# A change to a kernel

A Trainium2 kernel in raw Bass. Each change is traced through the code before it is run; then its result is given, and at the end why.

## The inputs

From the reference program:

~~~python
D_MODEL = 1024
BATCH = 1
SEQ = 512
DEPTH = 4
DEC_BATCH = 8
DEC_SEQ = 1
PAST_LEN = 512
PAGE_SIZE = 128
N_MIXERS = 3
N_RET_LAYERS = (DEPTH + 2) // 3
N_POOL_LAYERS = (DEPTH + 1) // 3
N_DSA_LAYERS = DEPTH // 3
RET_HEADS = 4
RET_KEY_DIM = D_MODEL // RET_HEADS
RET_VAL_DIM = 2 * RET_KEY_DIM
RET_CHUNK = 128
RET_IN = 2 * RET_HEADS * RET_KEY_DIM + 2 * RET_HEADS * RET_VAL_DIM
POOL_WINDOWS = (2, 4, 8, 16)
POOL_GROUP_DIM = D_MODEL // len(POOL_WINDOWS)
POOL_HIST = max(POOL_WINDOWS) - 1
ATTN_HEADS = 8
ATTN_HEAD_DIM = D_MODEL // ATTN_HEADS
IDX_HEADS = 4
IDX_DIM = 64
IDX_SCALE = (IDX_HEADS ** -0.5) * (IDX_DIM ** -0.5)
TOPK_MAX = 256
DSA_Q_BLOCK = 16
DSA_IN = 3 * D_MODEL + IDX_HEADS * IDX_DIM + IDX_DIM + IDX_HEADS
FFN_DIM = -(-8 * D_MODEL // (3 * 256)) * 256
ROPE_THETA = 10000.0
LN_EPS = 1e-5
DEEPNORM_ALPHA = (2.0 * DEPTH) ** 0.25
DEEPNORM_BETA = (8.0 * DEPTH) ** -0.25
kernel_name = "hybrid_retention_pool_dsa_decoder_step"
def setup_inputs(seed: int = 0) -> dict:
    key = jax.random.key(seed)
    ks = jax.random.split(key, 24)
    n_pages = PAST_LEN // PAGE_SIZE
    n_used = DEC_BATCH * n_pages
    n_phys = n_used + (n_used + 3) // 4
    def nrm(k, shape, scale):
        return jax.random.normal(k, shape, F32) * scale
    hv = RET_HEADS * RET_VAL_DIM
    return {
        "x_prompt": nrm(ks[0], (BATCH, SEQ, D_MODEL), 1.0),
        "x_sample": nrm(ks[1], (DEC_BATCH, DEC_SEQ, D_MODEL), 1.0),
        "state_ret": nrm(ks[2], (N_RET_LAYERS, DEC_BATCH, RET_HEADS, RET_KEY_DIM, RET_VAL_DIM), 0.5),
        "state_pool": nrm(ks[3], (N_POOL_LAYERS, DEC_BATCH, POOL_HIST, D_MODEL), 1.0),
        "cache_k": nrm(ks[4], (N_DSA_LAYERS, n_phys, PAGE_SIZE, ATTN_HEADS, ATTN_HEAD_DIM), 1.0),
        "cache_v": nrm(ks[5], (N_DSA_LAYERS, n_phys, PAGE_SIZE, ATTN_HEADS, ATTN_HEAD_DIM), 1.0),
        "cache_kidx": nrm(ks[6], (N_DSA_LAYERS, n_phys, PAGE_SIZE, IDX_DIM), 1.0),
        "page_table": jax.random.permutation(ks[7], n_phys)[:n_used].reshape(DEC_BATCH, n_pages).astype(jnp.int32),
        "ret_w_in": nrm(ks[8], (N_RET_LAYERS, D_MODEL, RET_IN), D_MODEL ** -0.5),
        "ret_norm_g": 1.0 + nrm(ks[9], (N_RET_LAYERS, hv), 0.02),
        "ret_w_out": nrm(ks[10], (N_RET_LAYERS, hv, D_MODEL), hv ** -0.5 * DEEPNORM_BETA),
        "pool_w_grp": nrm(ks[11], (N_POOL_LAYERS, len(POOL_WINDOWS), POOL_GROUP_DIM, POOL_GROUP_DIM),
                          POOL_GROUP_DIM ** -0.5 * DEEPNORM_BETA),
        "pool_scale": 1.0 + nrm(ks[12], (N_POOL_LAYERS, D_MODEL), 0.02),
        "dsa_w_in": nrm(ks[13], (N_DSA_LAYERS, D_MODEL, DSA_IN), D_MODEL ** -0.5),
        "dsa_w_out": nrm(ks[14], (N_DSA_LAYERS, D_MODEL, D_MODEL), D_MODEL ** -0.5 * DEEPNORM_BETA),
        "ffn_w_in": nrm(ks[15], (DEPTH, D_MODEL, 2 * FFN_DIM), D_MODEL ** -0.5),
        "ffn_w_out": nrm(ks[16], (DEPTH, FFN_DIM, D_MODEL), FFN_DIM ** -0.5 * DEEPNORM_BETA),
        "ln_g": 1.0 + nrm(ks[17], (DEPTH, 2, D_MODEL), 0.02),
        "ln_b": nrm(ks[18], (DEPTH, 2, D_MODEL), 0.02),
    }
def setup_inputs(seed=0):
    import zlib
    import numpy as np
    out = dict(_drawn_inputs(seed))
    spreads = {}
    factors = {'ret_norm_g': 8.0, 'pool_scale': 8.0}
    for name, (base, spread) in spreads.items():
        noise = np.random.default_rng([zlib.crc32(name.encode()), seed]).standard_normal(out[name].shape)
        drawn = base * np.exp(spread * noise) if base else spread * noise
        out[name] = __import__('jax').numpy.asarray(drawn.astype(out[name].dtype))
    for name, factor in factors.items():
        out[name] = (out[name] * factor).astype(out[name].dtype)
    return out
~~~

## The kernel

This version passes the check below. Parts that the changes do not touch are left out, as marked.

~~~python
from contextlib import ExitStack
import numpy as np
import concourse.bass as bass
from concourse import mybir
P = 128
D = 1024
DC = D // P
SEQ = 512
NB = 8
T = SEQ + NB
HALF = T // 2
QT = SEQ // P
# ... lines 13 to 15 left out
RH, RK, RV = 4, 256, 512
KC, VC = RK // P, RV // P
WINDOWS = (2, 4, 8, 16)
HIST = 15
# ... lines 20 to 30 left out
ASCALE = float(AD) ** -0.5
# ... lines 32 to 40 left out
for _l, _kind in enumerate(("ret", "pool", "dsa", "ret")):
# ... lines 42 to 47 left out
    STAGES += [(f"norm{_l}a", 1, 0), (f"up{_l}a", FA // 2, 4), (f"down{_l}a", 1, 8),
               (f"up{_l}b", FB // 2, 4), (f"down{_l}b", 1, 8), (f"norm{_l}b", 1, 0)]
STAGES += [("end", 1, 0)]
RET = dict(
    raw_qk=4, raw_v=4, sil_g=4, qk_hi=2, kn_hi=4, v_hi=5, att_hi=4, st_sc=8, sf_cp=2, gate_hi=5,
    rope=8, qs=4, qk_lo=2, kn_lo=4, v_lo=5, att_m=4, att_lo=4, sg_n=4, s_new=16, o_bn=5, o_ag=5, o_n=5,
    gate_m=5, gate_lo=5, z_add=8, sn_cp=1,
    rs_e=5, rs_p=5, kt=2, vt=5, att=4, o_mm=4, vb=8, so_mm=4, sf_mm=2, ot=5,
    head_in=48, sf_out=16, st_in0=32, st_in1=32, st_in2=32, st_in3=32,
# ... lines 57 to 62 stand in the diff
                  w_hi=0, w_lo=0, mm=0, w_in0=0, w_in1=0, w_in2=0, w_in3=0),
    "ret": RET,
# ... lines 65 to 72 stand in the diff
    "q": dict(pick=96, bias=4, d_raw=8, rot=8, d_rope=24, q_hi=8, q_lo=8, qs_cp=8,
              qi_t=2, qi_c=2, qm=13, prodi=1, ki_w=1, wcol=1, kx_t=8, kx_c=8, kx_mm=8, rel=2,
              lw=1, sc_mm=1, sc_cp=2, base=4),
    "kv": dict(d_raw=4, rot=2, d_rope=6, qa_h=2, qa_l=2, k_hi=2, k_lo=2, ks_cp=4, kk_tp=2, vv_tp=2, kn_cp=4, vn_cp=4,
               vv_hi=2, vv_lo=2, kv_out=128, s_mm=8, s_sc=8, nmx=8, p_exp=8, p_rc=8, p_n=8, p_tp=8, p_hi=8, p_lo=8,
               pv=2, o_hi=2, o_lo=2),
    "past": dict(sp_pick=48, row=10, row_t=1, row_c=1, b64_mm=1, b64=2, qc=8, kmm=8, kr_v=8, pz=1, s64=1, pr=1,
                 sm=2, smx=2, sm_e=1, sm_n=2, pt_t=1, dg=1, pc=1, ov=1, om=1, oh=1, osum=2, o_hi=1, o_lo=1,
                 **{f"kp_in{b}": 32 for b in range(8)}),
# ... lines 82 to 93 stand in the diff
        return name[:-1] + "_" + name[-1]
    return name
RET_UNITS = []
# ... lines 97 to 103 left out
class Marks:
    def __init__(self, nc, ctx):
        names = sorted({n for per in PER.values() for n in per} - set(SHARED))
        self.sem = {n: ctx.enter_context(nc.semaphore(n)) for n in names}
        self.sem.update({n: self.sem[by] for n, by in SHARED.items()})
        self.first, self.unit0, self.where = {}, {}, {}
        count, unit = dict.fromkeys(names, 0), 0
        for stage, passes, units in STAGES:
# ... lines 112 to 120 left out
    def here(self, stage, i=0):
        per, first = self.per(stage), self.first[stage]
        def at(name, k):
            name = SHARED.get(name, name)
            return self.sem[name], i * per.get(name, 0) + (first[name] + k)
# ... lines 126 to 132 left out
    def next_unit(self, stage, i, k, ahead):
# ... lines 134 to 142 left out
        while k >= units and kind_of(stage) != "ret":
# ... lines 144 to 154 left out
def passes(eng, n, first=0):
    if first:
        yield 0
    if n > 1:
# ... lines 159 to 165 stand in the diff
    return "sums" + stage[3:]
LAG = 3
EARLY = 4
# ... lines 169 to 180 left out
def trunk(nc, A, O):
    with ExitStack() as ctx:
        marks = Marks(nc, ctx)
        S = marks.sem
        V, C, G, M = nc.vector, nc.scalar, nc.gpsimd, nc.tensor
# ... lines 186 to 188 left out
        x_h = sb("x_h", [P, DC, T], F32R)
        x_l = sb("x_l", [P, DC, T], F32R)
# ... lines 191 to 193 left out
        rr = sb("rr", [P, 13984], F32R)
        wf = sb("wf", [P, 11924])
        rtab = sb("rtab", [P, 2, T])
        ident = sb("ident", [P, P])
# ... lines 198 to 204 left out
        ps = ctx.enter_context(nc.psum_tensor("ps", [P, 8, 512], F32))
# ... lines 206 to 210 left out
        sq, ln_e = view(wf, 2080, 2, T), view(wf, 2080, DC, T)
# ... lines 212 to 221 left out
        def normed(t):
# ... lines 223 to 231 left out
        ve, rs, mhalf = tiny[:, 40:45], tiny[:, 45:50], tiny[:, 50:51]
        lve, lrs = tiny[:, 51:56], tiny[:, 56:61]
        hist, inv, tail = wf[:, 6240:7264], wf[:, 7264:7328], wf[:, 7328:8352]
# ... lines 235 to 240 stand in the diff
        pe_ = view(wf, 3624, 2, SEQ)
        dtab, itab = view(wf, 6240, 2, T), view(wf, 7280, 2, T)
        bias, sc = wf[:, 8320:9600], wf[:, 9600:10752]
# ... lines 244 to 246 left out
        qi_h, qi_l = view(rr, 8320, 2, T), view(rr, 9360, 2, T)
        ki_h, ki_l = rr[:, 10400:10920], rr[:, 10920:11440]
        q_h, q_l = view(rr, 0, AH, T), view(rr, AH * T, AH, T)
        qa_h, qa_l, ka_h, ka_l = (rr[:, 8320 + n * T:8840 + n * T] for n in range(4))
        va_h, va_l = view(rr, 10400, QT, P), view(rr, 10912, QT, P)
        p_h, p_l = view(rr, 11424, 2, SEQ), view(rr, 12448, 2, SEQ)
# ... lines 253 to 260 left out
        scs, rel = wf[0:NB, 7280:7793], wf[0:32, 7796:8309]
# ... lines 262 to 264 left out
        lw, fold, expand = dsx[0:32, 608:616], dsx[0:32, 616:624], dsx[0:NB, 624:688]
        wcol = dsx[0:32, 688:689]
        base_i, base_f, base = (dsx[0:NB, 692 + 4 * n:696 + 4 * n] for n in range(3))
        idx_u, row, part = (wf[0:NB, 4660 + P * n:4660 + P * (n + 1)] for n in range(3))
# ... lines 269 to 280 left out
        def weights(stage, i, k):
            layer = int("".join(ch for ch in stage if ch.isdigit()))
            kind = kind_of(stage)
            if kind == "ret":
                if k < 12:
                    w = A["ret_w_in"][layer // 3].rearrange("(c p) n -> p c n", p=P)
                    part, c = [(0, k), (1, k - 2), (2, k - 4), (3, k - 8)][(k >= 2) + (k >= 4) + (k >= 8)]
# ... lines 288 to 336 left out
        def split_hi(act, stage, i, k):
            n, m = slot_of(stage, i, k), columns(stage, i, k)
            if kind_of(stage) == "ret":
                turn = (marks.unit(stage, i, k) // 4 + 1) * 16
            else:
                turn = (i * (marks.where[stage][1] // 4) + ((marks.unit0[stage] + k) // 4 + 1)) * 16
# ... lines 343 to 356 left out
        def multiply(pe, stage, i, k, rhs_h, rhs_l, cs, part=None):
            n = slot_of(stage, i, k)
            part = part or range(cs)
# ... lines 360 to 462 left out
        def _(pool):
# ... lines 464 to 538 left out
            def pool_out(stage):
                at = marks.here(stage)
                pool.wait_ge(*at("tail_cp", 2))
                pool.dma_start(O[4][0, 0], tail[0:HIST, :]).then_inc(S["pl_out"], 16)
                pool.dma_start(O[5][0, :, HIST - 1], tail[HIST:HIST + NB, :]).then_inc(S["pl_out"], 16)
                pool.dma_start(O[5][0, :, 0:HIST - 1], A["state_pool"][0][:, 1:HIST]).then_inc(S["pl_out"], 16)
# ... lines 545 to 578 left out
            def index_pages(stage):
                at = marks.here(stage)
                pool.wait_ge(S["pages_in"], 16)
                pool.wait_ge(*at("x_lo", 0))
# ... lines 583 to 595 left out
                    gather(at, "cache_v", b, 1)
            def table_back(stage):
                pool.wait_ge(*marks.here("past" + stage[4:])("ov", 1))
# ... lines 599 to 605 stand in the diff
                        load_tables("idx2")
                elif kind_of(stage) == "pool":
                    pool_out(stage)
                elif kind_of(stage) == "idx":
                    index_pages(stage)
                    kidx_out(stage)
                elif kind_of(stage) == "kv":
                    kv_out(stage, n)
                elif kind_of(stage) == "past":
                    past(stage)
                elif kind_of(stage) == "proj":
                    table_back(stage)
                elif kind_of(stage) == "ret":
                    last = "start" if stage == "ret0" else f"norm{int(stage[3:]) - 1}b"
                    pool.wait_ge(*marks.here(last)("x_lo", DC))
                    ret(stage)
        @block.scalar
        def _(act):
            def x_hi(at, c, ready):
                act.wait_ge(*at(ready, (c + 1) * (2 if ready == "x_t" else 1)))
                C.activation(x_h[:, c, :], x[:, c, :], ACT.Copy).then_inc(S["x_hi"], 1)
            def start(stage):
                at = marks.here(stage)
                act.wait_ge(*at("x_in", 48))
                C.activation(ident_r[:], ident[:], ACT.Copy).then_inc(S["idr"], 1)
# ... lines 631 to 634 left out
            def ret(stage):
                at0 = marks.here(stage)
                act.wait_ge(*at0("x_lo", 0))
                act.wait_ge(*at0("x_hi", 0))
                C.activation(x[:], x[:], ACT.Copy, scale=ALPHA).then_inc(S["xs"], 1)
                def before_gates(i):
# ... lines 641 to 646 left out
                    def raw_qk(n):
                        if i:
                            act.wait_ge(*marks.here(stage, i - 1)("ot", n + 1))
                        C.activation(halves(raw[:, n]), acc[slot_of(stage, i, n) % 2], ACT.Copy,
                                     scale=1.0 if n < 2 else RK ** -0.5).then_inc(S["raw_qk"], 1)
# ... lines 652 to 659 left out
                    def kn_hi(t):
                        act.wait_ge(*at("kt", t // 2 + 1))
                        C.activation(kn_h[:, t], ps[:, 4 + t // 2, (t % 2) * RK:(t % 2 + 1) * RK], ACT.Copy,
                                     scale=hc(i, t, t + 1)).then_inc(S["kn_hi"], 1)
# ... lines 664 to 670 left out
                    def att_hi(t):
# ... lines 672 to 678 left out
                    def gate_hi(i, t):
# ... lines 680 to 687 left out
                    def tail(n):
# ... lines 689 to 744 left out
                    if i == RH - 1:
# ... lines 746 to 749 left out
                        gate_hi(i, 4)
                def project(i):
                    last = i == RH - 1
                    for k in range(12, 20):
                        if k == 19 and last:
# ... lines 755 to 758 left out
                        if 12 < k < 19 and last:
# ... lines 760 to 763 left out
            def square(at, at_z, m):
                act.wait_ge(*at_z("z_add", m + 1))
                if m >= 2:
                    act.wait_ge(*at("sum_q", m - 1))
# ... lines 768 to 783 stand in the diff
                    for m in range(2):
                        if g:
                            act.wait_ge(*at("z_add", 2 * g - 1 + m))
                        C.activation(halves(ysc[:, m]), acc[m], ACT.Copy, scale=headc[:, 2 * g + m:2 * g + m + 1]
                                     ).then_inc(S["y_sc"], 1)
# ... lines 789 to 794 left out
            def index(stage):
                at = marks.here(stage)
                for k in range(4):
# ... lines 798 to 801 left out
                    if k < 3:
                        act.wait_ge(*at("d_rope", 3 * k + 3))
                        C.activation(qi_h[:, k, :] if k < 2 else ki_h, d_f[:, k % 2], ACT.Copy).then_inc(S["d_hi"], 1)
                act.wait_ge(*at("wi_tp", 1))
                C.activation(wi, view(ps[:, 6], 0, QT, P)[:, :, P - IH:P], ACT.Copy, scale=ISCALE).then_inc(S["ki_cp"], 1)
                C.activation(wi_s[0:NB, :], ps[0:NB, 7, P - IH:P], ACT.Copy, scale=ISCALE).then_inc(S["ki_cp"], 1)
# ... lines 808 to 815 left out
            def queries(stage):
                at = marks.here(stage)
                def point(n):
# ... lines 819 to 824 left out
                    elif n == 3:
                        act.wait_ge(*at("ki_w", 1))
                        C.activation(wcol, ps[0:32, 6, 301:302], ACT.Copy, scale=float(D)).then_inc(S["wcol"], 1)
                        C.activation(rel[:, PAST:PAST + 1], ps[0:32, 6, 300:301], ACT.Relu, scale=float(D)
                                     ).then_inc(S["rel"], 1)
                    elif 4 <= n < 4 + NB:
                        b = n - 4
                        act.wait_ge(*at("kx_t", b + 1))
                        C.activation(kiT[0:ID, b % 2], ps[0:ID, 7, :], ACT.Copy).then_inc(S["kx_c"], 1)
                    elif n == 13:
                        act.wait_ge(*at("kx_mm", NB))
                        C.activation(rel[:, 0:PAST], ps[0:32, 6, :], ACT.Relu).then_inc(S["rel"], 1)
# ... lines 837 to 891 left out
            def past(stage):
# ... lines 893 to 897 left out
                C.activation(sm, sm, ACT.Exp, bias=smc[:, 1:2], scale=ASCALE, accum_out=smc[:, 2:3]).then_inc(S["sm_e"], 1)
# ... lines 899 to 926 left out
            def last_norm(stage, which):
# ... lines 928 to 932 left out
                for c in range(DC):
                    act.wait_ge(*at("ln_e", c + 1))
                    col = which * DC + c
                    C.activation(x[:, c, :], ln_e[:, c], ACT.Identity, scale=lncol[:, 0, col:col + 1],
                                 bias=lncol[:, 1, col:col + 1]).then_inc(S["x_n"], 1)
# ... lines 938 to 942 left out
            def norm(stage, which):
# ... lines 944 to 946 left out
                for c in range(DC):
                    act.wait_ge(*at("ln_e", c + 1))
                    col = which * DC + c
# ... lines 950 to 956 stand in the diff
                        affine(x).then_inc(S["x_n"], 1)
                        x_hi(at, c, "x_n")
            for stage, n, units in STAGES:
                kind = kind_of(stage)
# ... lines 961 to 973 left out
                elif kind == "past":
                    past(stage)
                elif kind in ("up_a", "up_b"):
# ... lines 977 to 990 stand in the diff
                                ).then_inc(S["x_lo"], 1)
            def start(stage):
                at = marks.here(stage)
                for name, head_start in HEAD_START.items():
                    dve.sem_inc(S[name], head_start)
                for c in range(DC):
# ... lines 997 to 999 left out
                    if c:
                        x_lo(at, c - 1)
                x_lo(at, DC - 1)
                for k in range(2):
                    split_lo(dve, *marks.next_unit(next(s for s, _, u in STAGES if u), 0, 0, k))
            def add_up(at, m):
# ... lines 1006 to 1011 left out
                V.tensor_tensor(sum_s, sum_s, x[:, m, :], ALU.add).then_inc(S["sum_s"], 1)
                dve.wait_ge(*at("sq", m + 1))
                dve.wait_ge(*at("sum_q", m))
                V.tensor_tensor(sum_q, sum_q, sq[:, m % 2], ALU.add).then_inc(S["sum_q"], 1)
            def ret(stage):
# ... lines 1017 to 1019 left out
                def before_gates(i):
                    at = marks.here(stage, i)
                    def rope(n):
# ... lines 1023 to 1028 left out
                        V.tensor_tensor(f, two, cos, ALU.mult).then_inc(S["rope"], 1)
                        dve.wait_ge(*at("rope", 4 * n + 1))
                        V.tensor_tensor(two, two, sin, ALU.mult).then_inc(S["rope"], 1)
                        dve.wait_ge(*at("rope", 4 * n + 2))
                        V.tensor_tensor(f[:, 0], f[:, 0], two[:, 1], ALU.subtract).then_inc(S["rope"], 1)
                        V.tensor_tensor(f[:, 1], f[:, 1], two[:, 0], ALU.add).then_inc(S["rope"], 1)
                    def qk_lo(n):
                        dve.wait_ge(*at("qk_hi", n + 1))
                        V.tensor_tensor(qk_l[:, 2 * n:2 * n + 2], (q_f, k_f)[n],
                                        qk_h[:, 2 * n:2 * n + 2].bitcast(F32), ALU.subtract).then_inc(S["qk_lo"], 1)
# ... lines 1039 to 1059 left out
                    def att_lo(t):
# ... lines 1061 to 1093 left out
                    def gate_lo(i, t):
# ... lines 1095 to 1107 left out
                    def tail(n):
# ... lines 1109 to 1138 left out
                            V.tensor_copy(own, new_q[:, :, j]).then_inc(S["qs"], 1)
# ... lines 1140 to 1207 left out
                def project(i):
                    last = i == RH - 1
                    for k in range(12, 20):
                        dve.wait_ge(*unit_mark("mm", stage, i, k))
                        V.tensor_tensor(halves(x[:, k - 12]), acc[slot_of(stage, i, k) % 2], halves(x[:, k - 12]), ALU.add
                                        ).then_inc(S["z_add"], 1)
                        if not (last and k == 19):
                            split_next(split_lo, dve, stage, i, k)
                        if last:
                            dve.wait_ge(*marks.here(stage, i)("z_add", k - 11))
# ... lines 1218 to 1221 left out
            def pooling(stage):
                at = marks.here(stage)
                done = [0]
                def win_op(wait, issue):
                    if wait:
                        dve.wait_ge(*at("win", wait))
                    issue().then_inc(S["win"], 1)
                    done[0] += 1
                def residual(g):
                    if g == 0:
                        dve.wait_ge(*at("pl_tail", 2))
                    split_next(split_lo, dve, stage, 0, g)
                    for m in range(2):
                        dve.wait_ge(*at("y_sc", 2 * g + m + 1))
                        V.scalar_tensor_tensor(x[:, 2 * g + m], x[:, 2 * g + m], ALPHA, ysc[:, m], ALU.mult, ALU.add
                                               ).then_inc(S["z_add"], 1)
                        dve.wait_ge(*at("z_add", 2 * g + m + 1))
                        add_up(at, 2 * g + m)
                dve.wait_ge(*at("pl_in", 48))
                dve.wait_ge(*at("x_n", 0))
# ... lines 1242 to 1261 stand in the diff
                        win_op(0, lambda: V.tensor_reduce(dd[:, c, SEQ:T], past[:, c, :, HIST - w + 1:HIST], AX.X, ALU.add))
                    n = done[0]
                    win_op(n, lambda: V.tensor_tensor(dd[:, :, 0:16], dd[:, :, 0:16], xs[:, :, 0:16], ALU.subtract))
                    win_op(0, lambda: V.tensor_tensor(dd[:, :, SEQ:T], dd[:, :, SEQ:T], xd, ALU.add))
                    n = done[0]
                    win_op(n, lambda: V.scalar_tensor_tensor(dd[:, :, SEQ:T], dd[:, :, SEQ:T], 1.0 / w, xd, ALU.mult,
                                                             ALU.subtract))
                    assert done[0] == POOL_OPS[g], done
                    dve.wait_ge(*at("d_hi", g + 1))
                    V.tensor_tensor(d_l[:, 2 * g:2 * g + 2], dd, d_h[:, 2 * g:2 * g + 2].bitcast(F32), ALU.subtract
                                    ).then_inc(S["d_lo"], 1)
                    if g:
                        residual(g - 1)
                residual(3)
            def d_rotate(at, k, tab, slot, to, bank=4):
                dve.wait_ge(*at("rot", k + 1))
                dve.wait_ge(*at("d_rope", 3 * k))
                V.tensor_tensor(halves(d_t), ps[:, bank:bank + 2, 0:HALF], halves(tab[:, 1]), ALU.mult).then_inc(S["d_rope"], 1)
                V.tensor_tensor(d_f[:, to], d_raw[:, slot], tab[:, 0], ALU.mult).then_inc(S["d_rope"], 1)
                dve.wait_ge(*at("d_rope", 3 * k + 2))
                V.tensor_tensor(d_f[:, to], d_f[:, to], d_t, ALU.add).then_inc(S["d_rope"], 1)
            def index(stage):
                at = marks.here(stage)
                dve.wait_ge(*at("tab_in", 80))
                for k in range(4):
                    split_next(split_lo, dve, stage, 0, k)
                    if k < 3:
# ... lines 1289 to 1292 left out
                        dve.wait_ge(*at("d_hi", k + 1))
                        hi, lo = (qi_h[:, k, :], qi_l[:, k, :]) if k < 2 else (ki_h, ki_l)
                        V.tensor_tensor(lo, d_f[:, k % 2], hi.bitcast(F32), ALU.subtract).then_inc(S["d_lo"], 1)
                dve.wait_ge(*at("ki_cp", 4))
                for n in range(12):
                    t, h = n // 4 + 1, n % 4
                    w, to, ev = (t + 1) * P, SC_AT[t], (t - 1) * 5 + h
# ... lines 1300 to 1303 left out
                    else:
                        dve.wait_ge(*at("sc", ev))
                        V.scalar_tensor_tensor(sc[:, to:to + w], rl[:, n % 2, 0:w], wi[:, t, h:h + 1], sc[:, to:to + w],
                                               ALU.mult, ALU.add).then_inc(S["sc"], 1)
# ... lines 1308 to 1344 left out
                        V.tensor_scalar(lw, fold, wcol, None, ALU.mult).then_inc(S["lw"], 1)
# ... lines 1346 to 1362 left out
            def attend(stage, n):
# ... lines 1364 to 1406 left out
                for g in range(2 * n):
# ... lines 1408 to 1423 left out
                    for t in range(QT):
                        w, m, to = (t + 1) * P, 4 * q + t, BIAS_AT[t]
# ... lines 1426 to 1429 left out
                        V.tensor_tensor_reduce(out=pe_[:, t % 2, 0:w], in0=ps[:, 4 + t, 0:w], in1=bias[:, to:to + w],
                                               scale=ASCALE, scalar=-3.0e38, op0=ALU.add, op1=ALU.max,
# ... lines 1432 to 1453 left out
            def past(stage):
# ... lines 1455 to 1498 left out
                V.tensor_tensor(o_l[:, :, SEQ:T], osum.rearrange("p b h -> p h b"), o_h[:, :, SEQ:T].bitcast(F32),
                                ALU.subtract).then_inc(S["o_lo"], 1)
# ... lines 1501 to 1505 left out
            def up(stage, n):
                for i in passes(dve, n):
                    at = marks.here(stage, i)
                    for q in range(2):
# ... lines 1510 to 1513 left out
                        V.tensor_tensor(halves(h_raw[:, q]), acc[1], halves(sil[:, q]), ALU.mult).then_inc(S["h_raw"], 1)
# ... lines 1515 to 1517 left out
                        V.tensor_tensor(h_l[:, at_m, :], h_raw[:, q:q + 1], h_h[:, at_m, :].bitcast(F32),
                                        ALU.subtract).then_inc(S["h_lo"], 1)
            def down(stage, kind):
                at = marks.here(stage)
                for k in range(8):
                    dve.wait_ge(*unit_mark("mm", stage, 0, k))
                    if kind == "down_b":
                        V.tensor_tensor(halves(x[:, k]), acc[k % 2], halves(x[:, k]), ALU.add).then_inc(S["z_add"], 1)
                    else:
                        V.scalar_tensor_tensor(halves(x[:, k]), halves(x[:, k]), ALPHA, acc[k % 2], ALU.mult, ALU.add
                                               ).then_inc(S["z_add"], 1)
                    if kind == "down_a" or k < 7:
                        split_next(split_lo, dve, stage, 0, k)
                    if kind != "down_a":
                        dve.wait_ge(*at("z_add", k + 1))
                        add_up(at, k)
            def norm(stage):
# ... lines 1535 to 1546 left out
                V.tensor_tensor(lve, lve, lve, ALU.mult).then_inc(S["ln_v"], 1)
                dve.wait_ge(*at("stat", 3))
                dve.wait_ge(*at("ln_v", 2))
                V.tensor_tensor(lve, square, lve, ALU.subtract).then_inc(S["ln_v"], 1)
                dve.wait_ge(*at("ln_v", 3))
                V.tensor_scalar(lve, lve, 0.0, EPS, ALU.max, ALU.add).then_inc(S["ln_v"], 1)
                dve.wait_ge(*at("ln_sd", 1))
                V.reciprocal(lrs, lve).then_inc(S["ln_rs"], 1)
                if last_unit(stage):
                    split_next(split_lo, dve, *last_unit(stage))
# ... lines 1557 to 1562 stand in the diff
                    end = marks.here("end")
                    for name in ("st_out0", "st_out1", "st_out2", "st_out3", "sf_out", "pl_out"):
                        dve.wait_ge(*end(name, 0))
                    for c in range(DC):
                        dve.wait_ge(*at("ln_d", c + 1))
                        V.tensor_tensor(halves(ln_e[:, c]), halves(ln_e[:, c]), ps[:, 6:8, 0:HALF], ALU.mult
                                        ).then_inc(S["ln_e"], 1)
# ... lines 1570 to 1577 left out
                    return
                for c in range(DC):
                    dve.wait_ge(*at("ln_d", c + 1))
                    V.tensor_tensor(halves(ln_e[:, c]), halves(ln_e[:, c]), ps[:, 6:8, 0:HALF], ALU.mult
# ... lines 1582 to 1590 stand in the diff
                    start(stage)
                elif kind == "ret":
                    ret(stage)
                elif kind == "pool":
# ... lines 1595 to 1600 left out
                    attend(stage, n)
                elif kind == "past":
                    past(stage)
                elif kind in ("up_a", "up_b"):
# ... lines 1605 to 1611 stand in the diff
            def turn(out, src, n):
                return M.transpose(out, src, ident[0:n, 0:n])
            def start(stage):
                at = marks.here(stage)
                pe.wait_ge(*at("x_in", 48))
                for c in range(DC):
                    if c >= 2:
                        pe.wait_ge(*at("x_t", 2 * c - 2))
                    for t in range(QT):
                        mm = turn(ps[:, 4 + c % 2, t * P:(t + 1) * P], xin[:, t, c * P:(c + 1) * P], P)
                    mm.then_inc(S["x_tp"], 1)
                    turn(ps[:, 6 + c % 2, 0:NB], xin_s[0:NB, c * P:(c + 1) * P], NB).then_inc(S["xs_tp"], 1)
            def ret(stage):
# ... lines 1625 to 1632 left out
                def unit(i, k):
# ... lines 1634 to 1636 left out
                    else:
                        pe.wait_ge(*marks.here(stage)("z_add", place - 1))
# ... lines 1639 to 1642 left out
                def project(i):
                    at = marks.here(stage, i)
                    for b, t in ((0, 3), (1, 5)):
                        pe.wait_ge(*at("gate_lo", t))
# ... lines 1647 to 1651 left out
                for i in range(RH):
# ... lines 1653 to 1729 left out
                    def tail(n):
# ... lines 1731 to 1803 left out
                        read_states(i, 3)
                        turn_outputs(i, 4, ("s_new", 2 * NB))
                        project(i)
# ... lines 1807 to 1822 stand in the diff
                    pe.wait_ge(*(at("y_sc", 2 * g) if g else at("z_add", 0)))
                    slot = slot_of(stage, 0, g) % 2
                    wh, wl = (w[:, slot, 0:512].rearrange("p (c n) -> p c n", c=2) for w in (w_h, w_l))
                    for m in range(2):
                        for b, cols in enumerate(prompt_halves()):
                            for c in range(2):
                                to = slice(m * P, (m + 1) * P)
                                mm = three(ps[:, 2 * m + b, 0:HALF], wh[:, c, to], wl[:, c, to],
                                           d_h[:, 2 * g + c, cols], d_l[:, 2 * g + c, cols], c == 0, c == 1)
                    mm.then_inc(S["mm"], 1)
            def rotate(at, k, m, slot, bank=4):
                for b, cols in enumerate(prompt_halves()):
                    mm = M.matmul(ps[:, bank + b, 0:HALF], m, d_raw[:, slot, cols], start=True, stop=True)
                mm.then_inc(S["rot"], 1)
            def index(stage):
                at = marks.here(stage)
                pe.wait_ge(*at("z_add", 0))
# ... lines 1840 to 1856 left out
                turn(ps[0:NB, 7, 384:448], d_f[0:ID, 0, SEQ:T], ID).then_inc(S["wi_tp"], 1)
                pe.wait_ge(*at("d_lo", 3))
# ... lines 1859 to 2042 left out
            def norm(stage, before):
                at = marks.here(stage)
                held = stage not in ("norm0b", "norm3b")
                pe.wait_ge(*at("z_add", -1))
# ... lines 2047 to 2052 left out
                for n, (total, name) in enumerate(((sum_s, "sum_s"), (sum_q, "sum_q"))):
                    pe.wait_ge(*at(name, 0))
                    for t in range(QT + 1):
                        first = t * P if t < QT else T - P
# ... lines 2057 to 2062 left out
                for b, cols in enumerate(prompt_halves()):
                    for t in range(QT + 1):
                        a, e = max(t * P, cols.start), min(t * P + P, cols.stop)
                        if a < e:
                            first = t * P if t < QT else T - P
# ... lines 2068 to 2073 left out
            for stage, n, units in STAGES:
# ... lines 2075 to 2090 left out
                    project(stage)
                elif kind in ("up_a", "up_b"):
                    up(stage, n)
                elif kind == "down_a":
# ... lines 2095 to 2101 stand in the diff
                    def sample(b):
                        pe.wait_ge(*at("ln_d", 0))
                        for c in range(4 * b, 4 * b + 4):
                            mm = turn(ps[0:NB, 4 + b, (c % 4) * P:(c % 4 + 1) * P], x[:, c, SEQ:T], P)
                        mm.then_inc(S["ys_tp"], 1)
                    pe.wait_ge(*at("z_add", 0))
                    for c in range(DC):
                        pe.wait_ge(*at("x_n", c + 1 - DC))
                        if c >= 4:
                            pe.wait_ge(*(at("y_cv", (c - 3) // 2) if c % 2 else at("y_cp", (c - 2) // 2)))
                        for t in range(QT):
                            mm = turn(ps[:, c % 4, t * P:(t + 1) * P], x[:, c, t * P:(t + 1) * P], P)
# ... lines 2114 to 2117 left out
def constants():
    f = np.float32
    pos = np.concatenate([np.arange(SEQ), np.full(NB, PAST)]).astype(f)
    def table(half, rows):
        inv = np.power(f(10000.0), -np.arange(half, dtype=f) / f(half)).astype(f)
# ... lines 2123 to 2138 left out
    inv = np.concatenate([1.0 / np.minimum(w, np.arange(16) + 1) for w in WINDOWS]).astype(f)
# ... lines 2140 to 2162 left out
~~~

## The check

Each version is built for the chip and then run in the instruction-level simulator with its race detector on. The run must end, and the outputs must be finite and agree with the reference within bounds. A version can fail by a data race, a semaphore race, a deadlock, NaN or inf, wrong values, a read of memory that it has not written, or a refusal by the build. The simulator fills memory that was never written with NaN and refuses most reads of bytes that still belong to an earlier tile. The race detector takes semaphore waits and drains, with what follows from them, as order. Queue order serves between TensorE's matmuls and transposes, except in the row-tile case below; on another engine it does not order a compute instruction's write after an earlier compute instruction's read, whatever the distance. It also counts as data races, when nothing orders them, two engines on one PSUM bank and 32-partition quadrant, reads included; two matmuls from different row tiles of one tiling mode into one bank and quadrant; and two Pool instructions in which different Q7 cores both read or both write the same 16 partitions, the cores being counted from each operand's start partition. A wait on an engine's compute instruction covers its earlier compute instructions. Most reads of SBUF or PSUM bytes last written under another tensor's name are refused, padding included.

## Change 1, to the kernel above

~~~diff
--- before.py
+++ after.py
@@ -57,6 +57,8 @@
     st_out0=32, st_out1=32, st_out2=32, st_out3=32, xs=0)
 NORM = dict(stat=3, ln_v=4, ln_sd=1, ln_rs=1, ln_b=1, ln_d=8, ln_e=8, x_n=8, x_hi=8, x_lo=8)
 STAT_AT = 300
+WIDE = WINDOWS[-1]
+NORM_POOL = dict(NORM, x_hi=2, x_lo=2)
 HEAD_START = dict(z_add=8, h_lo=2, sil=1, h_raw=1, d_rope=3, o_lo=1, p_lo=1, pv=1, vv_tp=1)
 PER = {
     "start": dict(x_tp=8, xs_tp=8, x_t=16, x_hi=8, x_lo=8, x_in=48, const=16 * 3, pages_in=16, tiny_c=2, carried=0, idr=1, **HEAD_START,
@@ -65,8 +67,8 @@
     "up_a": dict(sil=2, h_raw=2, h_hi=2, h_lo=2), "up_b": dict(sil=2, h_raw=2, h_hi=2, h_lo=2),
     "down_a": dict(z_add=8), "down_b": dict(z_add=8, sq=8, sum_s=8, sum_q=8),
     "sums": dict(sq=8, sum_s=8, sum_q=8),
-    "norm": NORM,
-    "pool": dict(pl_in=16 * 3, pl_tail=2, pl_hist=2, pl_out=16 * 3, tail_cp=2, win=48, d_hi=4, d_lo=4, y_sc=8,
+    "norm": NORM, "norm_pool": NORM_POOL,
+    "pool": dict(pl_in=16 * 3, pl_tail=2, pl_hist=2, pl_out=16 * 3, tail_cp=2, w_id=2, w_mm=1, w_cp=1, win=41, d_hi=4, d_lo=4, y_sc=8,
                  z_add=8, sq=8, sum_s=8, sum_q=8),
     "idx": dict(tab_in=16 * 5, kv_out=32, d_raw=4, rot=3, d_rope=9, d_hi=3, d_lo=3, wi_tp=1,
                 ki_cp=4, s_idx=12, rl=12, sc=15, sv_i=3, kx_in=16 * 32, pt_in=16 * 3, pk_in=16),
@@ -82,12 +84,14 @@
     "proj": dict(z_add=8, sq=8, sum_s=8, sum_q=8, rtab_in=16),
     "end": dict(y_tp=8, ys_tp=2, y_cp=5, y_cv=5, y_out=64),
 }
-SHARED = dict(ki_w="qs", wcol="att", kx_t="att_m", kx_c="att_hi", kx_mm="att_lo", rel="gate_hi", lw="gate_lo",
+SHARED = dict(w_id="p_exp", w_mm="s_mm", w_cp="vv_hi", ki_w="qs", wcol="att", kx_t="att_m", kx_c="att_hi", kx_mm="att_lo", rel="gate_hi", lw="gate_lo",
               sc_mm="gate_m", sc_cp="kn_hi", b64_mm="sf_cp", b64="kt", qi_t="o_ag", qi_c="o_bn", qm="o_mm",
               prodi="o_n", pt_t="ot", om="qk_hi", oh="kn_lo", dg="qk_lo", ov="rope", osum="s_new", sm_e="sg_n", sm_n="sil_g",
               smx="raw_qk", sm="so_mm", pr="st_sc", s64="v_hi")
 def kind_of(stage):
     name = "".join(ch for ch in stage if not ch.isdigit())
+    if stage == "norm0b":
+        return "norm_pool"
     if name.startswith("norm"):
         return "norm"
     if name[:-1] in ("up", "down"):
@@ -159,7 +163,7 @@
         with eng.Fori(first, n - 1) as i:
             yield i
     yield n - 1
-POOL_OPS = [9, 20, 33, 48]
+POOL_OPS = [9, 20, 33, 41]
 SC_AT = [0, 0, 2 * P, 5 * P]
 BIAS_AT = [0, P, 3 * P, 6 * P]
 def sums(stage):
@@ -235,6 +239,7 @@
         win = [view(wf, 8352, 2, SEQ), view(wf, 9376, 2, SEQ)]
         dd, ysc = view(wf, 10400, 2, T), view(wf, 4160, 2, T)
         d_h, d_l = view(rr, 0, DC, T), view(rr, DC * T, DC, T)
+        w_now, w_was = (rr[:, 2 * DC * T + n * P:2 * DC * T + (n + 1) * P] for n in range(2))
         d_raw, d_f, d_t = view(wf, 0, 2, T), view(wf, 1040, 2, T), wf[:, 2080:2600]
         rl = view(wf, 2600, 2, SEQ)
         kn, vn = view(wf, 2600, QT, P), view(wf, 3112, QT, P)
@@ -599,7 +604,7 @@
                 pool.dma_start(rtab[:], A["ret_tab"].rearrange("a p t -> p a t")).then_inc(S["rtab_in"], 16)
             there = [s for s, _, _ in STAGES]
             for stage, n, units in STAGES:
-                if kind_of(stage) == "norm":
+                if kind_of(stage) in ("norm", "norm_pool"):
                     if stage == "norm0a" and "pool1" in there:
                         load_pool("pool1")
                     elif stage == "norm1a" and "idx2" in there:
@@ -768,16 +773,24 @@
                 C.activation(sq[:, m % 2], x[:, m, :], ACT.Square).then_inc(S["sq"], 1)
             def pooling(stage):
                 at = marks.here(stage)
+                C.activation(w_now, ident[:], ACT.Copy, scale=1.0 / WIDE - 1.0).then_inc(S["w_id"], 1)
+                C.activation(w_was, ident[:], ACT.Copy, scale=1.0 / WIDE).then_inc(S["w_id"], 1)
                 act.wait_ge(*at("pl_in", 48))
                 for b in range(2):
                     act.wait_ge(*at("pl_tail", b + 1))
-                    C.activation(tail[0:HIST + NB, b * SEQ:(b + 1) * SEQ], ps[0:HIST + NB, 4 + b, :], ACT.Copy
+                    C.activation(tail[0:HIST + NB, b * SEQ:(b + 1) * SEQ], ps[0:HIST + NB, b, :], ACT.Copy
                                  ).then_inc(S["tail_cp"], 1)
+                def wide_copy():
+                    act.wait_ge(*at("w_mm", 1))
+                    act.wait_ge(*at("d_lo", 3))
+                    C.activation(dd[:, :, 0:SEQ], ps[:, 4:6, :], ACT.Copy).then_inc(S["w_cp"], 1)
                 def d_hi(g):
                     act.wait_ge(*at("win", POOL_OPS[g]))
                     C.activation(d_h[:, 2 * g:2 * g + 2], dd, ACT.Copy).then_inc(S["d_hi"], 1)
                 d_hi(0)
                 for g in range(4):
+                    if g == 2:
+                        wide_copy()
                     if g < 3:
                         d_hi(g + 1)
                     act.wait_ge(*unit_mark("mm", stage, 0, g))
@@ -950,7 +963,9 @@
                     def affine(to):
                         return C.activation(to[:, c, :], ln_e[:, c], ACT.Identity, scale=lncol[:, 0, col:col + 1],
                                             bias=lncol[:, 1, col:col + 1])
-                    if c == 0:
+                    if stage == "norm0b" and c < DC - 2:
+                        affine(x).then_inc(S["x_n"], 1)
+                    elif c == 0:
                         affine(x_h).then_inc(S["x_hi"], 1)
                         affine(x).then_inc(S["x_n"], 1)
                     else:
@@ -977,14 +992,14 @@
                     up(stage, n)
                 elif kind in ("down_a", "down_b", "proj"):
                     down(stage, kind != "down_a")
-                elif kind == "norm":
+                elif kind in ("norm", "norm_pool"):
                     (last_norm if stage == f"norm{DEPTH - 1}b" else norm)(stage, 2 * layer + (stage[-1] == "b"))
                 elif kind == "end":
                     pass
         @block.vector
         def _(dve):
-            def x_lo(at, c, normed=False):
-                dve.wait_ge(*at("x_hi", c + 1))
+            def x_lo(at, c, normed=False, skipped=0):
+                dve.wait_ge(*at("x_hi", c + 1 - skipped))
                 if normed:
                     dve.wait_ge(*at("x_n", c + 1))
                 V.tensor_tensor(x_l[:, c, :], x[:, c, :], x_h[:, c, :].bitcast(F32), ALU.subtract
@@ -1242,20 +1257,31 @@
                 for g, w in enumerate(WINDOWS):
                     xs = x[:, 2 * g:2 * g + 2, 0:SEQ]
                     xd = x[:, 2 * g:2 * g + 2, SEQ:T]
-                    last = xs
-                    for l in range(g + 1):
-                        to, sh, n = win[l % 2], 2 ** l, done[0]
-                        win_op(n, lambda: V.tensor_tensor(to[:, :, sh:SEQ], last[:, :, sh:SEQ], last[:, :, 0:SEQ - sh],
-                                                          ALU.add))
-                        win_op(0, lambda: V.tensor_copy(to[:, :, 0:sh], last[:, :, 0:sh]))
-                        last = to
-                    n = done[0]
-                    if g:
+                    table = inv[:, 16 * g:16 * g + 16].rearrange("p (o t) -> p o t", o=1).to_broadcast([P, 2, 16])
+                    if w == WIDE:
                         dve.wait_ge(*at("d_lo", g))
-                    table = inv[:, 16 * g:16 * g + 16].rearrange("p (o t) -> p o t", o=1).to_broadcast([P, 2, 16])
-                    win_op(n, lambda: V.scalar_tensor_tensor(dd[:, :, 16:SEQ], last[:, :, 16:SEQ], 1.0 / w,
-                                                             xs[:, :, 16:SEQ], ALU.mult, ALU.subtract))
-                    win_op(0, lambda: V.tensor_tensor(dd[:, :, 0:16], last[:, :, 0:16], table, ALU.mult))
+                        dve.wait_ge(*at("w_cp", 1))
+                        win_op(0, lambda: V.tensor_tensor(dd[:, :, 0:16], dd[:, :, 0:16], xs[:, :, 0:16], ALU.add))
+                        n = done[0]
+                        win_op(n, lambda: V.scalar_tensor_tensor(dd[:, :, 1:16:2], xs[:, :, 0:1].to_broadcast([P, 2, 8]),
+                                                                 1.0 / WIDE, dd[:, :, 1:16:2], ALU.mult, ALU.add))
+                        n = done[0]
+                        win_op(n, lambda: V.scalar_tensor_tensor(dd[:, :, 0:16], dd[:, :, 0:16], float(WIDE), table,
+                                                                 ALU.mult, ALU.mult))
+                    else:
+                        last = xs
+                        for l in range(g + 1):
+                            to, sh, n = win[l % 2], 2 ** l, done[0]
+                            win_op(n, lambda: V.tensor_tensor(to[:, :, sh:SEQ], last[:, :, sh:SEQ], last[:, :, 0:SEQ - sh],
+                                                              ALU.add))
+                            win_op(0, lambda: V.tensor_copy(to[:, :, 0:sh], last[:, :, 0:sh]))
+                            last = to
+                        n = done[0]
+                        if g:
+                            dve.wait_ge(*at("d_lo", g))
+                        win_op(n, lambda: V.scalar_tensor_tensor(dd[:, :, 16:SEQ], last[:, :, 16:SEQ], 1.0 / w,
+                                                                 xs[:, :, 16:SEQ], ALU.mult, ALU.subtract))
+                        win_op(0, lambda: V.tensor_tensor(dd[:, :, 0:16], last[:, :, 0:16], table, ALU.mult))
                     dve.wait_ge(*at("pl_hist", 2))
                     past = ps[:, 6 + g // 2, (g % 2) * 240:(g % 2) * 240 + 240].rearrange("p (c b t) -> p c b t", c=2, b=NB)
                     for c in range(2):
@@ -1557,6 +1583,7 @@
                 def copy_rows(c):
                     dve.wait_ge(*end("y_tp", c + 1))
                     V.tensor_copy(yout[:, :, c * P:(c + 1) * P], view(ps[:, c % 4], 0, QT, P)).then_inc(S["y_cv"], 1)
+                skipped = DC - 2 if stage == "norm0b" else 0
                 less_mean(EARLY)
                 dve.wait_ge(*at("ln_b", 1))
                 if stage == f"norm{DEPTH - 1}b":
@@ -1582,9 +1609,10 @@
                                     ).then_inc(S["ln_e"], 1)
                     if c + EARLY + 1 < DC:
                         less_mean(c + EARLY + 1)
-                    if c:
+                    if c and not skipped:
                         x_lo(at, c - 1, True)
-                x_lo(at, DC - 1, True)
+                for c in (range(skipped, DC) if skipped else (DC - 1,)):
+                    x_lo(at, c, True, skipped)
             for stage, n, units in STAGES:
                 kind = kind_of(stage)
                 if kind == "start":
@@ -1605,7 +1633,7 @@
                     up(stage, n)
                 elif kind in ("down_a", "down_b", "proj"):
                     down(stage, kind)
-                elif kind == "norm":
+                elif kind in ("norm", "norm_pool"):
                     norm(stage)
         @block.tensor
         def _(pe):
@@ -1807,16 +1835,35 @@
             def pooling(stage):
                 at = marks.here(stage)
                 pe.wait_ge(*at("x_n", 0))
+                pe.wait_ge(*at("z_add", 0))
                 for c in range(DC):
-                    mm = turn(ps[0:HIST + NB, 4 + c // 4, (c % 4) * P:(c % 4 + 1) * P], x[:, c, SEQ - HIST:T], P)
+                    mm = turn(ps[0:HIST + NB, c // 4, (c % 4) * P:(c % 4 + 1) * P], x[:, c, SEQ - HIST:T], P)
                     if c % 4 == 3:
                         mm.then_inc(S["pl_tail"], 1)
                 pe.wait_ge(*at("pl_in", 48))
+                pe.wait_ge(*at("ln_e", 0))
                 n = NB * HIST
                 for c in range(DC):
                     mm = turn(ps[:, 6 + c // 4, (c % 4) * n:(c % 4 + 1) * n], hist[0:n, c * P:(c + 1) * P], n)
                     if c % 4 == 3:
                         mm.then_inc(S["pl_hist"], 1)
+                def wide_window(m):
+                    pe.wait_ge(*at("w_id", 2))
+                    pe.wait_ge(*at("x_lo", 0))
+                    c = DC - 2 + m
+                    for j in range(WIDE):
+                        first = j + j % 2
+                        for part in (x_h, x_l):
+                            mm = M.matmul(ps[:, 4 + m, first:SEQ], w_was if j else w_now, part[:, c, first - j:SEQ - j],
+                                          start=(j == 0 and part is x_h), stop=(j == WIDE - 1 and part is x_l))
+                    if m:
+                        mm.then_inc(S["w_mm"], 1)
+                wide_window(0)
+                for g in range(4):
+                    if g == 1:
+                        wide_window(1)
+                    elif g == 0:
+                        pe.wait_ge(*at("tail_cp", 2))
                 for g in range(4):
                     pe.wait_ge(*unit_mark("w_lo", stage, 0, g))
                     pe.wait_ge(*at("d_lo", g + 1))
@@ -2095,7 +2142,7 @@
                     down(stage, FA)
                 elif kind == "down_b":
                     down(stage, FB)
-                elif kind == "norm":
+                elif kind in ("norm", "norm_pool"):
                     norm(stage, None)
                 elif kind == "end":
                     at = marks.here(stage)
~~~

### Trace

1. Hunks in order.
   - PER/NORM: `NORM_POOL` has x_hi=2 and x_lo=2. The pool stage gains w_id=2, w_mm=1, w_cp=1, and win drops from 48 to 41.
   - SHARED: w_id, w_mm, w_cp ride on p_exp, s_mm, vv_hi. `kind_of("norm0b")` becomes "norm_pool".
   - `POOL_OPS` ends in 41. New views `w_now`, `w_was` sit in `rr`.
   - Pool queue, ACT, DVE and PE dispatch accept "norm_pool".
   - ACT pooling: two scaled identities, tail copies from banks 0 and 1, and `wide_copy` from banks 4 and 5.
   - ACT norm: norm0b skips x_h for c<6. DVE norm skips x_l likewise.
   - DVE pooling: the window of 16 becomes three small ops.
   - PE pooling: tail to banks 0 and 1, `wide_window` into banks 4 and 5, extra waits.

2. Counts of `win`. Group 0 has 2 window ops, 2 for `dd`, 2 reductions and 3 closers, so 9. Group 1 adds 11 for 20, and group 2 adds 13 for 33. Group 3 now has 3+2+3=8, giving 41. The assert and `win=41` agree.

3. Counts of x_hi/x_lo in norm0b. ACT c=0..5 takes `affine(x)` only. c=6 and c=7 take the else branch: `affine(x)` then `x_hi(at, c, "x_n")`, which waits x_n 7 and 8. That gives 2 increments. DVE runs c in range(6, 8) and waits `c + 1 - skipped` = 1 and 2, plus x_n 7 and 8. That is 2 x_lo increments, matching the table. Inside the loop `if c and not skipped` suppresses the others.

4. Does a later reader need x_h or x_l of chunks 0..5? Pooling multiplies `d_h`, `d_l`. The printed wait at ret starts uses `"start"` or norm2b, never norm0b. norm1a refills all eight. Left-out lines that name kinds cannot be checked.

5. Space and prior users of `w_now`. 2*DC*T = 8320, so the views are 8320:8448 and 8448:8576. `d_l` ends at 8320 and `rr` has 13984 columns, so they fit. ACT writes them with no wait of its own. Older readers would be layer 0 FFN matmuls. ACT has waited on ln_e 8 of norm0b. DVE issued that after z_add, which waits on the last `mm`, and a wait covers earlier instructions. The write is ordered. The source `ident` was covered by `x_in` 48. PE waits w_id 2 before use, so both views are written before the first read. The next use of those columns follows norm1a, whose sums depend on y_sc and so on matmuls issued after the wide ones.

6. Banks 0 and 1 for the tail. Last use is the down0b accumulators, read by DVE with z_add. PE now has `pe.wait_ge(*at("z_add", 0))` before the first transpose. ACT copies bank 0 after pl_tail 1 while PE writes bank 1: different banks. The group matmuls rewrite banks 0..3, and PE passes `tail_cp` 2 in the g==0 arm of the small loop, before them. No collision there.

7. Banks 4 and 5. DVE uses in norm0b precede x_n 8, which PE waits for with `at("x_n", 0)`; ln_e 0 covers banks 6 and 7 before the history transposes. `wide_window(0)` writes bank 4, `wide_window(1)` bank 5, and only m=1 increments w_mm. Matmuls complete in program order, so w_mm 1 covers both. ACT reads `ps[:, 4:6, :]` after it. Nothing printed writes those banks again inside pooling; norm1a's matmuls follow sums that depend on y_sc of groups 2 and 3, issued on ACT after `wide_copy`.

8. Window arithmetic by hand. j=0: first=0, 512 columns, weight 1/16-1, start on x_h. This covers the whole bank, so later terms add on written bits. j=1: first=2, source 1:511; column 1 misses x[0]. j=2: first=2, source 0:510, complete. j=3: first=4, source 1:509; column 3 misses x[0]. j=15: first=16, source 1:497; column 15 misses x[0]. Even j loses nothing. So exactly odd columns 1..15 lack x[0]/16, and `dd[:, :, 1:16:2]` with 8 elements adds it. Sources never go negative.

9. First 16 columns on DVE. dd = S/16 - x. Op 1 adds x, op 2 completes S, op 3 multiplies by 16 and by 1/min(16,t+1). The common line then subtracts x. Columns 16.. already hold S/16 - x. The values are right. Both weights are exact in few mantissa bits, and x is supplied as high plus low parts, so precision resembles the other split products.

10. Waits among those ops. Op 1 follows d_lo 3 and w_cp 1. Op 2 waits win 34, op 3 win 35. The subtract waits `done[0]` after the two reductions, 38. Reductions write only columns SEQ:T, whose old readers are d_hi 3 and d_lo 3, both waited. ACT's `d_hi(3)` waits win 41, which lies behind DVE's w_cp wait, so ACT's own write of dd is covered through that chain. `wide_copy` overwrites dd after d_lo 3, and d_lo 3 followed d_hi 3.

11. Could it hang? ACT at g=1 issues d_hi(2) and y_sc. DVE g=2 gives d_lo 3 and then residual(1), needing y_sc 3 and 4, already ahead of `wide_copy`. ACT g=2 waits w_mm and d_lo 3; neither needs group 3. DVE group 3 then gets w_cp, gives win 41, and ACT goes on to d_hi(3). PE reaches w_mm after w_id, x_lo and earlier transposes, and then tail_cp, which ACT supplies before needing `mm` 0. The placement of the squares is left out. Printed y_sc waits (z_add 2 at g=1, m=1) require sq 1 earlier, which places them at an iteration's end. No cycle appears.

12. Shared semaphores. Printed stages give p_exp, s_mm, vv_hi only to kv, much later than pool. kv offsets come from `first[name]`, so a count of 2, 1 or 1 beforehand shifts waits consistently. If another engine raises vv_hi, layers of dependent work separate the two. None of the three has a head start.

13. Operand legality. The F32R matmuls have N from 496 to 512, within one bank. Output starts and counts are even. Source starts may be odd, and the Trainium skill asks only for element alignment. `scalar_tensor_tensor` gets SBUF operands starting at partition 0, with broadcasts of size-one dimensions only. The ACT read of PSUM spans two banks with matching shape [P,2,512]. The identity operands are written as F32R by ACT, as `ident_r` is.

14. Weighing. No fault was found. The riskiest new access is ACT overwriting `dd` in `wide_copy` and reading banks 4:6, closed by `act.wait_ge(*at("d_lo", 3))` and `act.wait_ge(*at("w_mm", 1))`. Residual risk lies in unseen lines that depend on kind "norm" and in builder rules for the odd-start moving operand. The forecast is a pass.

Verdict before the run: it passes the check (chance of passing: 87 in 100).

### Result

The version passed the check. It also gave the right result on a Trainium2 chip.

## Why change 1 passed

A near version failed with a data race:

~~~text
PsumBankConflict: PSUM bank conflict (core 0): DVE READ(ps) and the earlier Activation READ(ps) both use PSUM bank 4, partitions 0-31, and nothing orders them: the earlier instruction is Activation instruction #426 and engine DVE is only synchronized with Activation instructions through #425.
Prior Instruction I-3196 : ACT Activation wait:S[d_lo]>=3 out=[dt.float32@wf_set+10416:[[11924, 128], [520, 2], [1, 496]]] in=[dt.float32@ps_set+2064:[[4096, 128], [512, 2], [1, 496]], 0, 1, 0] func=ActivationFunctionType.Copy  update:S[vv_hi]++1
[cut]
~~~

From that version to this one:

~~~diff
--- before.py
+++ after.py
@@ -784,5 +784,5 @@
                     act.wait_ge(*at("w_mm", 1))
                     act.wait_ge(*at("d_lo", 3))
-                    C.activation(dd[:, :, 16:SEQ], ps[:, 4:6, 16:SEQ], ACT.Copy).then_inc(S["w_cp"], 1)
+                    C.activation(dd[:, :, 0:SEQ], ps[:, 4:6, :], ACT.Copy).then_inc(S["w_cp"], 1)
                 def d_hi(g):
                     act.wait_ge(*at("win", POOL_OPS[g]))
@@ -1261,6 +1261,6 @@
                     if w == WIDE:
                         dve.wait_ge(*at("d_lo", g))
-                        dve.wait_ge(*at("w_mm", 1))
-                        win_op(0, lambda: V.tensor_tensor(dd[:, :, 0:16], ps[:, 4:6, 0:16], xs[:, :, 0:16], ALU.add))
+                        dve.wait_ge(*at("w_cp", 1))
+                        win_op(0, lambda: V.tensor_tensor(dd[:, :, 0:16], dd[:, :, 0:16], xs[:, :, 0:16], ALU.add))
                         n = done[0]
                         win_op(n, lambda: V.scalar_tensor_tensor(dd[:, :, 1:16:2], xs[:, :, 0:1].to_broadcast([P, 2, 8]),
@@ -1294,6 +1294,4 @@
                                                              ALU.subtract))
                     assert done[0] == POOL_OPS[g], done
-                    if w == WIDE:
-                        dve.wait_ge(*at("w_cp", 1))
                     dve.wait_ge(*at("d_hi", g + 1))
                     V.tensor_tensor(d_l[:, 2 * g:2 * g + 2], dd, d_h[:, 2 * g:2 * g + 2].bitcast(F32), ALU.subtract
~~~

The delicate place is the handover of the window of 16 out of PSUM. Tensor fills banks 4 and 5, and both ACT and DVE need the result. In this version only ACT reads those banks, in `C.activation(dd[:, :, 0:SEQ], ps[:, 4:6, :], ACT.Copy)`. DVE takes its columns from SBUF as `dd[:, :, 0:16]`, after `dve.wait_ge(*at("w_cp", 1))`. ACT's copy waits for `w_mm` 1 and `d_lo` 3, so the banks are full and the old `dd` has been read.

The near version split the work. ACT copied columns 16 onward, while DVE read `ps[:, 4:6, 0:16]` after waiting for `d_lo` and `w_mm`, neither of which follows that ACT copy. Its `w_cp` wait stood later, after the assert. The message names that ACT copy, `wait:S[d_lo]>=3`, raising `vv_hi`, which carries `w_cp`. It says DVE was synchronized with ACT only through #425, while the copy is #426.

Disjoint columns do not help: the message counts two reads of one bank and quadrant. The PSUM page gives the same rule and reports such read pairs colliding on trn2. The run shown for the near version is the checker's; a chip run of it is not run. The changed lines remove DVE's read of banks 4 and 5 and move the `w_cp` wait before its first use of `dd`.

The trace in hindsight. The forecast was right. Step 10 decided it: "Op 1 follows d_lo 3 and w_cp 1". Steps 7 and 14 add ACT's waits, but no step asks whether DVE and ACT could read bank 4 together, which is the near fault. Step 11 has the order wrong: "PE reaches w_mm after w_id, x_lo and earlier transposes, and then tail_cp". The `tail_cp` 2 wait stands at g == 0, before `wide_window(1)` raises `w_mm`. ACT issues both tail copies before `wide_copy`, so no cycle follows. The doubt about odd-start moving operands is settled for this kernel by the build and the chip run. Steps 4, 11 and 12 rested partly on left-out lines.

To carry over. When a change moves work into PSUM and both ACT and DVE need the result, check that their reads of each bank and quadrant are ordered even where the columns are disjoint, or that one engine copies all of it to SBUF and the other waits for that copy.
